# A change to a kernel

A Trainium2 kernel in Tile for eight cores. Each change is traced through the code before it is run; then its result is given, and at the end why.

## The inputs

From the reference program:

~~~python
D_MODEL = 1024
BATCH = 1
SEQ = 1024
DEPTH = 1
CHUNK = 128
SG_HEADS = 8
SG_WIDTH = D_MODEL
SG_HEAD_DIM = SG_WIDTH // SG_HEADS
CV_WIDTH = D_MODEL
CV_K = 31
FFN_DIM = 2816
FFN_K = 3
EPS = 1e-6
IN_COLS = 2 * SG_WIDTH + 2 * CV_WIDTH + 2 * D_MODEL
kernel_name = "hybrid_gmlp_conformer_convffn_encoder"
_drawn_inputs = setup_float32
def setup_float32(seed: int = 0) -> dict:
    key = jax.random.key(0)
    ks = jax.random.split(key, 20)
    f32 = jnp.float32
    L, D = DEPTH, D_MODEL
    def nrm(k, shape, scale):
        return jax.random.normal(k, shape, f32) * scale
    return {
        "x": jax.random.normal(ks[0], (BATCH, SEQ, D), f32),
        "norm1_g": 1.0 + nrm(ks[1], (L, D), 0.02),
        "w_in": nrm(ks[2], (L, D, IN_COLS), D ** -0.5),
        "sg_ln_g": 1.0 + nrm(ks[3], (L, SG_WIDTH), 0.02),
        "sg_ln_b": nrm(ks[4], (L, SG_WIDTH), 0.02),
        "sg_w": nrm(ks[5], (L, SG_HEADS, CHUNK, CHUNK), CHUNK ** -0.5),
        "sg_b": 1.0 + nrm(ks[6], (L, SG_HEADS, CHUNK), 0.1),
        "w_a_out": nrm(ks[7], (L, SG_WIDTH, D), SG_WIDTH ** -0.5),
        "cv_dw_w": nrm(ks[8], (L, CV_K, CV_WIDTH), CV_K ** -0.5),
        "cv_dw_b": nrm(ks[9], (L, CV_WIDTH), 0.02),
        "cv_ln_g": 1.0 + nrm(ks[10], (L, CV_WIDTH), 0.02),
        "cv_ln_b": nrm(ks[11], (L, CV_WIDTH), 0.02),
        "w_b_out": nrm(ks[12], (L, CV_WIDTH, D), CV_WIDTH ** -0.5),
        "w_o": nrm(ks[13], (L, D, D), D ** -0.5),
        "norm2_g": 1.0 + nrm(ks[14], (L, D), 0.02),
        "w_up": nrm(ks[15], (L, D, 2 * FFN_DIM), D ** -0.5),
        "ffn_dw_w": nrm(ks[16], (L, FFN_K, FFN_DIM), FFN_K ** -0.5),
        "ffn_dw_b": nrm(ks[17], (L, FFN_DIM), 0.02),
        "w_down": nrm(ks[18], (L, FFN_DIM, D), FFN_DIM ** -0.5),
        "final_g": 1.0 + nrm(ks[19], (D,), 0.02),
    }
def setup_float32(seed=0):
    import zlib
    import numpy as np
    out = dict(_drawn_inputs(seed))
    spreads = {}
    factors = {'norm1_g': 3.482,
     'sg_ln_g': 8.0,
     'sg_ln_b': 8.0,
     'cv_dw_b': 18.937,
     'cv_ln_g': 62.352,
     'cv_ln_b': 64.0,
     'norm2_g': 12.288,
     'ffn_dw_b': 16.894,
     'final_g': 8.047,
     'sg_b': 3.819}
    for name, (base, spread) in spreads.items():
        noise = np.random.default_rng([zlib.crc32(name.encode()), seed]).standard_normal(out[name].shape)
        drawn = base * np.exp(spread * noise) if base else spread * noise
        out[name] = __import__('jax').numpy.asarray(drawn.astype(out[name].dtype))
    for name, factor in factors.items():
        out[name] = (out[name] * factor).astype(out[name].dtype)
    return out
def setup_inputs():
    return {k: jnp.asarray(v).astype(jnp.bfloat16) for k, v in setup_float32(0).items()}
~~~

## The kernel

This version passes the check below. Lines that stand in the diff are not repeated here, as marked.

~~~python
from contextlib import ExitStack
import concourse.bass as bass
import concourse.tile as tile
from concourse import mybir
from concourse.masks import make_identity
BF = mybir.dt.bfloat16
F32 = mybir.dt.float32
ACT = mybir.ActivationFunctionType
OP = mybir.AluOpType
ALL = ("core_a", "core_b", "hbm")
GROUPS = [list(range(8))]
P = 128
EPS = 1e-6
MB = [128, 128, 96]
def input_shard_spec():
    return {
        "cv_dw_w": (None, None, ALL),
        "cv_dw_b": (None, ALL),
        "ffn_dw_w": (None, None, ALL),
        "ffn_dw_b": (None, ALL),
        "x": (None, ALL, None),
    }
def kernel(tc: tile.TileContext, ins: dict, outs: list) -> None:
    nc = tc.nc
    out = outs[0]
    V, A, G, PE, SP = nc.vector, nc.scalar, nc.gpsimd, nc.tensor, nc.sync
    pid = SP.partition_id()
    with ExitStack() as ctx:
# ... lines 29 to 36 stand in the diff
            return ov.tile(list(shape), dt, name=name, offset=int(kb * 1024))
# ... lines 38 to 71 stand in the diff
        SP.dma_start(out=sgw[:], in_=ins["sg_w"][0].rearrange("h i j -> i h j"))
        sgb = T([1, 1024], BF, "sgb")
        SP.dma_start(out=sgb[:], in_=ins["sg_b"][0].rearrange("h i -> (h i)").unsqueeze(0))
        gB, bB = O([P, 1024], BF, "gB", 22.5), O([P, 1024], BF, "bB", 24.5)
        SP.dma_start(out=gB[:], in_=ins["sg_ln_g"].broadcast_to([P, 1024]))
        SP.dma_start(out=bB[:], in_=ins["sg_ln_b"].broadcast_to([P, 1024]))
        cg, cb, g2 = (T([P, 8], BF, n) for n in ("cg", "cb", "g2"))
        for t, n in ((cg, "cv_ln_g"), (cb, "cv_ln_b"), (g2, "norm2_g")):
            SP.dma_start(out=t[:], in_=ins[n][0].rearrange("(k p) -> p k", p=P))
        wa, wb, wo = (T([P, 8, 1024], BF, n) for n in ("wa", "wb", "wo"))
        def load_rows(w, name):
            v = ins[name][0].rearrange("(r p) c -> p r c", p=P)
# ... lines 84 to 157 stand in the diff
                s = sems.pop()
                n = cc.remote_dma_broadcast_einops(dst, src, remote_sem=s, **kw)
                cc.wait_inc(s, n, acquire=[dst])
            def a2a(dst, src):
                send(dst, src, rearrange="R p S f -> S p R f")
            def ag(dst, src):
                send(dst, src, repeat="R p f -> S p R f")
            def rstd(ssq, n):
                t = rot.tile([P, 1], F32, name="rs_t")
                if n == 2:
                    G.tensor_scalar(t[:], ssq[:, 0:1], ssq[:, 1:2], EPS, OP.add, OP.add)
                else:
                    G.tensor_scalar(t[:], ssq[:, 0:1], EPS, None, OP.add)
# ... lines 171 to 210 stand in the diff
                    PE.matmul(
                        pm[:].rearrange("p (r t) -> p r t", r=4),
                        win_ag[:, k, gi, :],
                        nr[:, t * 4 : (t + 1) * 4, k, :],
# ... lines 215 to 235 stand in the diff
                    PE.matmul(pm[:], nr[:, c, k, :], w[:, k, :], start=(k == 0), stop=(k == 7))
# ... lines 237 to 243 stand in the diff
                pc = MM()
                for i in range(8):
                    for b in range(4):
                        PE.matmul(
                            pc[32 * b : 32 * b + 32, :],
                            cw[:, b * 8 + i, :],
                            X[:, b, i + t * 512 : i + t * 512 + 512],
                            start=(i == 0),
                            stop=(i == 7),
                            tile_position=(0, 32 * b),
                        )
                sl = slice(t * 4, t * 4 + 4)
                pv = pc[:].rearrange("p (s t) -> p s t", s=4)
                A.activation(csend[:, sl, :], pv, ACT.Identity, bias=cvb[:, 0:1])
# ... lines 258 to 265 stand in the diff
                PE.matmul(pstat[:, s, 1:2], csq[:, s, :], ones[:, 0:1], start=True, stop=True)
# ... lines 267 to 277 stand in the diff
                V.bn_stats(st[:, i, :], vr[:, 1024 + i * 512 : 1536 + i * 512])
            V.bn_aggr(mv[:], st[:])
            rv = rstd(mv[:, 1:2], 1)
            vn = T([P, 1024], BF, "vn")
# ... lines 282 to 287 stand in the diff
                for j in range(4):
                    h = i * 4 + j
                    o = pm[:, j * P : (j + 1) * P]
# ... lines 291 to 323 stand in the diff
            V.tensor_tensor(sm[:, 2:3], sm[:, 0:1], sm[:, 0:1], OP.mult)
# ... lines 325 to 339 stand in the diff
                V.tensor_tensor(cn[:, sl, :], cn[:, sl, :], rb[:, 1:2, :].to_broadcast([P, 4, P]), OP.subtract)
                for r in range(q * 4, q * 4 + 4):
                    A.activation(ct[:, r, :], cn[:, r, :], ACT.Tanh, bias=cbh[:, r : r + 1], scale=cgh[:, r : r + 1])
                    V.tensor_scalar(cy[:, r, :], cn[:, r, :], cgh[:, r : r + 1], cbh[:, r : r + 1], OP.mult, OP.add)
                for r in range(q * 4, q * 4 + 4, 2):
# ... lines 345 to 428 stand in the diff
                for i in range(2):
                    for r in range(8):
                        PE.matmul(
                            py[i][:],
                            arecv[b][:m, r, :],
                            wd[b][:m, r, i * 512 : (i + 1) * 512],
                            start=(b == 0 and r == 0),
                            stop=(b == 2 and r == 7),
                        )
# ... lines 438 to 450 stand in the diff
~~~

## The check

Each version is built for the chip and then run in the instruction-level simulator with its race detector on. The run must end, and the outputs must be finite and agree with the reference within bounds. A version can fail by a data race, a semaphore race, a deadlock, NaN or inf, wrong values, a read of memory that it has not written, or a refusal by the build. The simulator fills memory that was never written with NaN and refuses most reads of bytes that still belong to an earlier tile. Tile gives a tile its slot at its first write; tiles of one tag take their slots in the order in which the code first writes them, while other ready work may be reordered; a deadlock over slots is found when the kernel is built. The race detector takes semaphore waits and drains, with what follows from them, as order. Queue order serves between TensorE's matmuls and transposes, except in the row-tile case below; on another engine it does not order a compute instruction's write after an earlier compute instruction's read, whatever the distance. It also counts as data races, when nothing orders them, two engines on one PSUM bank and 32-partition quadrant, reads included; two matmuls from different row tiles of one tiling mode into one bank and quadrant; and two Pool instructions in which different Q7 cores both read or both write the same 16 partitions, the cores being counted from each operand's start partition. A wait on an engine's compute instruction covers its earlier compute instructions. Most reads of SBUF or PSUM bytes last written under another tensor's name are refused, padding included.

## Change 1, to the kernel above

~~~diff
--- before.py
+++ after.py
@@ -29,8 +29,8 @@
         sb = ctx.enter_context(tc.sbuf_pool(name="sb", bufs=1))
         ov = ctx.enter_context(tc.sbuf_pool(name="ov", bufs=1))
         rot = ctx.enter_context(tc.sbuf_pool(name="rot", bufs=2))
-        ps = ctx.enter_context(tc.psum_pool(name="ps", bufs=7))
-        pst = ctx.enter_context(tc.psum_pool(name="pst", bufs=1))
+        ps = ctx.enter_context(tc.psum_pool(name="ps", bufs=6))
+        pst = ctx.enter_context(tc.psum_pool(name="pst", bufs=2))
         def T(shape, dt, name):
             return sb.tile(list(shape), dt, name=name)
         def O(shape, dt, name, kb):
@@ -38,34 +38,37 @@
         def MM(shape=(P, 512)):
             return ps.tile(list(shape), F32, tag="mm", name="mm")
         def TP():
-            return pst.tile([P, 8, P], BF, tag="tp", name="tp")
+            return pst.tile([P, 4, P], BF, tag="tp", name="tp")
         nrecv = T([P, 8, 1024], BF, "nrecv")
         uvrecv = T([P, 8, 256], BF, "uvrecv")
         grecv = T([P, 8, 256], BF, "grecv")
         crecv = T([P, 8, P], BF, "crecv")
         srecv = T([P, 8, 2], F32, "srecv")
+        r1c = T([P, 8, 1], F32, "r1c")
+        rrow = T([1, 8, 2, P], BF, "rrow")
         arecv = [T([P, 8, P], BF, f"arecv{b}") for b in range(3)]
-        recvs = [nrecv, uvrecv, grecv, crecv, srecv, *arecv]
+        recvs = [nrecv, uvrecv, grecv, crecv, srecv, r1c, rrow, *arecv]
         w_in = ins["w_in"]
         xo = T([P, 1024], BF, "xo")
         for i in range(2):
             SP.dma_start(out=xo[:, i * 512 : (i + 1) * 512], in_=ins["x"][0, :, i * 512 : (i + 1) * 512])
         g1 = T([P, 8], BF, "g1")
-        A.dma_start(out=g1[:], in_=ins["norm1_g"][0].rearrange("(k p) -> p k", p=P))
+        SP.dma_start(out=g1[:], in_=ins["norm1_g"][0].rearrange("(k p) -> p k", p=P))
         win_ag = O([P, 8, 2, P], BF, "win_ag", 0)
         win_uv = O([P, 8, 256], BF, "win_uv", 4)
         win_gg = O([P, 8, 256], BF, "win_gg", 8)
         def wslice(c0, n, k0, k1):
             return w_in[0, k0 * P : k1 * P, bass.ds(pid * n + c0, n)].rearrange("(k p) c -> p k c", p=P)
-        for gi, c0 in ((1, 3072), (0, 2048)):
-            SP.dma_start(out=win_ag[:, :, gi, :], in_=wslice(c0, 128, 0, 8))
         for k0 in (0, 4):
-            SP.dma_start(out=win_uv[:, k0 : k0 + 4, :], in_=wslice(0, 256, k0, k0 + 4))
+            for gi, c0 in ((1, 3072), (0, 2048)):
+                SP.dma_start(out=win_ag[:, k0 : k0 + 4, gi, :], in_=wslice(c0, 128, k0, k0 + 4))
         taps = T([32, P], BF, "taps")
         G.memset(taps[:], 0.0)
         SP.dma_start(out=taps[0:31, :], in_=ins["cv_dw_w"][0])
         cvb = T([P, 1], BF, "cvb")
         SP.dma_start(out=cvb[:], in_=ins["cv_dw_b"].rearrange("o c -> c o"))
+        for k0 in (0, 4):
+            SP.dma_start(out=win_uv[:, k0 : k0 + 4, :], in_=wslice(0, 256, k0, k0 + 4))
         for k0 in (0, 4):
             SP.dma_start(out=win_gg[:, k0 : k0 + 4, :], in_=wslice(4096, 256, k0, k0 + 4))
         sgw = O([P, 8, P], BF, "sgw", 20.5)
@@ -84,74 +87,28 @@
             for r in range(8):
                 SP.dma_start(out=w[:, r, :], in_=v[:, r, :])
         load_rows(wa, "w_a_out")
-        load_rows(wb, "w_b_out")
-        load_rows(wo, "w_o")
-        wup = T([P, 8, 704], BF, "wup")
-        for k0 in range(0, 8, 2):
-            for i in range(2):
-                SP.dma_start(
-                    out=wup[:, k0 : k0 + 2, i * 352 : (i + 1) * 352],
-                    in_=ins["w_up"][0, k0 * P : (k0 + 2) * P, bass.ds(pid * 352 + i * 2816, 352)].rearrange(
-                        "(k p) c -> p k c", p=P
-                    ),
-                )
-        fw, fb = T([P, 3, 3], BF, "fw"), T([P, 3], BF, "fb")
-        for b in range(3):
-            m = MB[b]
-            SP.dma_start(out=fw[:m, b, :], in_=ins["ffn_dw_w"][0, :, b * P : b * P + m].rearrange("k c -> c k"))
-            SP.dma_start(out=fb[:m, b : b + 1], in_=ins["ffn_dw_b"][:, b * P : b * P + m].rearrange("o c -> c o"))
-        fg = T([P, 1024], BF, "fg")
-        SP.dma_start(out=fg[:], in_=ins["final_g"][:].unsqueeze(0).broadcast_to([P, 1024]))
-        wd = [T([P, 8, 1024], BF, "wd0"), wa, None]
-        wdv = ins["w_down"][0].rearrange("(r f) c -> f r c", r=8)
-        def load_wd(b):
-            for r in range(8):
-                SP.dma_start(out=wd[b][: MB[b], r, :], in_=wdv[b * P : b * P + MB[b], r, :])
-        load_wd(0)
+        warm = T([P, 512], BF, "warm")
+        V.memset(warm[:], 0.0)
+        wact = T([P, 1], F32, "wact")
+        V.memset(wact[:], 0.0)
+        A.activation(wact[:], wact[:], ACT.Gelu_apprx_tanh)
         ident = T([P, P], BF, "ident")
         make_identity(nc, ident[:])
+        mhalf = T([P, 1], F32, "mhalf")
+        G.memset(mhalf[:], -0.5)
+        ones = T([P, P], BF, "ones")
+        G.memset(ones[:], 1.0)
         identf = T([P, P], F32, "identf")
         V.tensor_copy(identf[:], ident[:])
-        ones = T([P, P], BF, "ones")
-        G.memset(ones[:], 1.0)
-        onesf = T([P, P], F32, "onesf")
-        G.memset(onesf[:], 1.0)
         hT = O([P, 1056], BF, "hT", 26.5)
         G.memset(hT[:, 0:15], 0.0)
         G.memset(hT[:, 1039:1056], 0.0)
-        e4 = T([P, 32], BF, "e4")
-        for j in range(4):
-            V.tensor_copy(e4[32 * j : 32 * j + 32, :], ident[32 * j : 32 * j + 32, 32 * j : 32 * j + 32])
-        wsc = MM((P, 4, 8))
-        for b in range(4):
-            for j in range(4):
-                PE.matmul(
-                    wsc[32 * j : 32 * j + 32, b, :],
-                    taps[:, 32 * b : 32 * b + 32],
-                    ident[0:32, 8 * j : 8 * j + 8],
-                    start=True,
-                    stop=True,
-                    tile_position=(0, 32 * j),
-                )
-        cw = T([P, 32, 32], BF, "cw")
-        V.scalar_tensor_tensor(
-            cw[:],
-            e4[:].unsqueeze(1).to_broadcast([P, 32, 32]),
-            0.5,
-            wsc[:].rearrange("p b i -> p (b i)").unsqueeze(2).to_broadcast([P, 32, 32]),
-            OP.mult,
-            OP.mult,
-        )
-        g1f, g2f = T([P, 8], F32, "g1f"), T([P, 8], F32, "g2f")
-        V.tensor_copy(g1f[:], g1[:])
-        G.tensor_copy(g2f[:], g2[:])
-        cgh, cbh = T([P, 8], F32, "cgh"), T([P, 8], F32, "cbh")
-        V.tensor_scalar(cgh[:], cg[:], 0.5, None, OP.mult)
-        V.tensor_scalar(cbh[:], cb[:], 0.5, None, OP.mult)
-        mhalf = T([P, 1], F32, "mhalf")
-        G.memset(mhalf[:], -0.5)
+        def warmup(n):
+            pm = MM()
+            for _ in range(n):
+                PE.matmul(pm[:], warm[:, 0:P], warm[:], start=True, stop=True)
         NAG = 4
-        nsems = 2 * NAG + 4 + 3 + 2
+        nsems = 2 * NAG + 3 + 4 + 3 + 2
         with tc.collective(replica_groups=GROUPS, shared_outs=[t[:] for t in recvs], sems=nsems) as cc:
             sems = list(cc.sems)
             def send(dst, src, **kw):
@@ -171,40 +128,83 @@
                 r = rot.tile([P, 1], F32, name="rs_r")
                 G.tensor_tensor(r[:], t[:], mhalf[:], OP.pow)
                 return r
-            def sumsq(src, dst, eng):
-                if eng is A:
-                    junk = rot.tile([P, 512], BF, name="junk")
-                    A.activation(junk[:], src, ACT.Square, scale=1.0 / 32, accum_out=dst)
-                else:
-                    junk = rot.tile([P, 512], BF, name="junkv")
-                    V.scalar_tensor_tensor(junk[:], src, 1.0 / 1024, src, OP.mult, OP.mult, accum_out=dst)
-            def norm_T_ag(src, ssq, g, nn, nsend):
-                r = rstd(ssq, 2)
-                V.tensor_scalar(nn[:, 0:512], src[:, 0:512], r[:], None, OP.mult)
-                A.activation(nn[:, 512:1024], src[:, 512:1024], ACT.Copy, scale=r[:])
+            def sumsq(src, dst):
+                junk = rot.tile([P, 512], BF, name="junk")
+                A.activation(junk[:], src, ACT.Square, scale=1.0 / 32, accum_out=dst)
+            nsend = T([P, 8, P], BF, "nsend")
+            nfl = nsend[:].rearrange("p a b -> p (a b)")
+            def transposes(src, h):
                 tp = TP()
-                for k in range(8):
-                    PE.transpose(tp[:, k, :], nn[:, k * P : (k + 1) * P], ident[:])
-                for q in range(NAG):
-                    for k in range(q * 8 // NAG, (q + 1) * 8 // NAG):
-                        if k % 2 == 0:
-                            V.tensor_scalar(nsend[:, k, :], tp[:, k, :], g[:, k : k + 1], None, OP.mult)
-                        else:
-                            A.activation(nsend[:, k, :], tp[:, k, :], ACT.Copy, scale=g[:, k : k + 1])
-                    sl = slice(q * 1024 // NAG, (q + 1) * 1024 // NAG)
-                    ag(nrecv[:, :, sl], nsend[:].rearrange("p a b -> p (a b)")[:, sl])
+                for k in range(4):
+                    PE.transpose(tp[:, k, :], src[:, (h * 4 + k) * P : (h * 4 + k + 1) * P], ident[:])
+                return tp
+            def send_T(src, g, h):
+                tp = transposes(src, h)
+                n = NAG // 2
+                w = 4 // n
+                for q in range(n):
+                    k0 = h * 4 + q * w
+                    V.tensor_tensor(
+                        nsend[:, k0 : k0 + w, :],
+                        tp[:, q * w : (q + 1) * w, :],
+                        g[:, k0 : k0 + w].unsqueeze(2).to_broadcast([P, w, P]),
+                        OP.mult,
+                    )
+                    sl = slice(k0 * P, (k0 + w) * P)
+                    ag(nrecv[:, :, sl], nfl[:, sl])
+            def send_row(r, dst):
+                pr = MM((1, P))
+                PE.matmul(pr[:], r[:], identf[:], start=True, stop=True)
+                rs = rot.tile([1, 2, P], BF, name="rs_row")
+                V.tensor_copy(rs[:, 0, :], pr[:])
+                V.tensor_tensor(rs[:, 1, :], pr[:], rs[:, 0, :], OP.subtract)
+                ag(dst[:].rearrange("o r a t -> o r (a t)"), rs[:].rearrange("o a t -> o (a t)"))
+            Rb = T([P, 1024], F32, "Rb")
+            def bcast_row(row):
+                for t in range(2):
+                    pr = MM()
+                    for a in range(2):
+                        PE.matmul(
+                            pr[:].rearrange("p (r t) -> p r t", r=4),
+                            ones[0:1, :],
+                            row[:, t * 4 : (t + 1) * 4, a, :],
+                            start=(a == 0),
+                            stop=(a == 1),
+                        )
+                    A.copy(Rb[:, t * 512 : (t + 1) * 512], pr[:])
             nr = nrecv[:].rearrange("p r (k t) -> p r k t", k=8)
+            warmup(6)
+            for h in range(2):
+                send_T(xo, g1, h)
             ss1 = T([P, 2], F32, "ss1")
-            sumsq(xo[:, 0:512], ss1[:, 0:1], V)
-            sumsq(xo[:, 512:1024], ss1[:, 1:2], A)
-            nn = T([P, 1024], BF, "nn")
-            nsend = T([P, 8, P], BF, "nsend")
-            norm_T_ag(xo, ss1, g1f, nn, nsend)
-            wsT = O([P, 8, P], BF, "wsT", 28.75)
-            tp = TP()
-            for h in range(8):
-                PE.transpose(tp[:, h, :], sgw[:, h, :], ident[:])
-            V.tensor_copy(wsT[:], tp[:])
+            for i in range(2):
+                sumsq(xo[:, i * 512 : (i + 1) * 512], ss1[:, i : i + 1])
+            r1 = rstd(ss1, 2)
+            send_row(r1, rrow)
+            ag(r1c[:], r1[:])
+            wsc = MM((P, 4, 8))
+            for b in range(4):
+                for j in range(4):
+                    PE.matmul(
+                        wsc[32 * j : 32 * j + 32, b, :],
+                        taps[:, 32 * b : 32 * b + 32],
+                        ident[0:32, 8 * j : 8 * j + 8],
+                        start=True,
+                        stop=True,
+                        tile_position=(0, 32 * j),
+                    )
+            e4 = T([P, 32], BF, "e4")
+            for j in range(4):
+                G.tensor_copy(e4[32 * j : 32 * j + 32, :], ident[32 * j : 32 * j + 32, 32 * j : 32 * j + 32])
+            cw = T([P, 32, 32], BF, "cw")
+            V.scalar_tensor_tensor(
+                cw[:],
+                e4[:].unsqueeze(1).to_broadcast([P, 32, 32]),
+                0.5,
+                wsc[:].rearrange("p b i -> p (b i)").unsqueeze(2).to_broadcast([P, 32, 32]),
+                OP.mult,
+                OP.mult,
+            )
             acc = {(gi, t): MM() for t in range(2) for gi in (1, 0)}
             for k in range(8):
                 for (gi, t), pm in acc.items():
@@ -215,21 +215,64 @@
                         start=(k == 0),
                         stop=(k == 7),
                     )
+                if k == 3:
+                    bcast_row(rrow)
             X = O([P, 4, 1032], BF, "X", 12)
             for t in range(2):
+                sl = slice(t * 512, (t + 1) * 512)
+                gr = rot.tile([P, 512], F32, name="f4", bufs=4)
+                V.tensor_tensor(gr[:], acc[1, t][:], Rb[:, sl], OP.mult)
+                ar = rot.tile([P, 512], F32, name="f4", bufs=4)
+                V.tensor_tensor(ar[:], acc[0, t][:], Rb[:, sl], OP.mult)
                 tg = rot.tile([P, 512], BF, name="tg")
-                A.activation(tg[:], acc[1, t][:], ACT.Tanh, scale=0.5)
+                A.activation(tg[:], gr[:], ACT.Tanh, scale=0.5)
                 V.scalar_tensor_tensor(
-                    hT[:, 15 + t * 512 : 15 + (t + 1) * 512], tg[:], 1.0, acc[0, t][:], OP.add, OP.mult
+                    hT[:, 15 + t * 512 : 15 + (t + 1) * 512], tg[:], 1.0, ar[:], OP.add, OP.mult
                 )
-            hv = hT[:]
             for j in range(4):
                 for b in range(4):
-                    eng = G if (j + b) % 2 else A
-                    eng.dma_start(
+                    SP.dma_start(
                         out=X[32 * j : 32 * j + 32, b, 0:1031],
                         in_=hT[32 * b : 32 * b + 32, 8 * j : 8 * j + 1031],
                     )
+            load_rows(wb, "w_b_out")
+            load_rows(wo, "w_o")
+            wup = T([P, 8, 704], BF, "wup")
+            for k0 in range(0, 8, 2):
+                for i in range(2):
+                    SP.dma_start(
+                        out=wup[:, k0 : k0 + 2, i * 352 : (i + 1) * 352],
+                        in_=ins["w_up"][0, k0 * P : (k0 + 2) * P, bass.ds(pid * 352 + i * 2816, 352)].rearrange(
+                            "(k p) c -> p k c", p=P
+                        ),
+                    )
+            fw, fb = T([P, 3, 3], BF, "fw"), T([P, 3], BF, "fb")
+            G.memset(fw[:, 2, :], 0.0)
+            G.memset(fb[:, 2:3], 0.0)
+            for b in range(3):
+                m = MB[b]
+                SP.dma_start(out=fw[:m, b, :], in_=ins["ffn_dw_w"][0, :, b * P : b * P + m].rearrange("k c -> c k"))
+                SP.dma_start(out=fb[:m, b : b + 1], in_=ins["ffn_dw_b"][:, b * P : b * P + m].rearrange("o c -> c o"))
+            fg = T([P, 1024], BF, "fg")
+            SP.dma_start(out=fg[:], in_=ins["final_g"][:].unsqueeze(0).broadcast_to([P, 1024]))
+            wd = [T([P, 8, 1024], BF, "wd0"), wa, None]
+            wdv = ins["w_down"][0].rearrange("(r f) c -> f r c", r=8)
+            def load_wd(b):
+                for r in range(8):
+                    SP.dma_start(out=wd[b][: MB[b], r, :], in_=wdv[b * P : b * P + MB[b], r, :])
+            load_wd(0)
+            wsT = O([P, 8, P], BF, "wsT", 28.75)
+            for h in range(2):
+                tp = TP()
+                for k in range(4):
+                    PE.transpose(tp[:, k, :], sgw[:, h * 4 + k, :], ident[:])
+                V.tensor_copy(wsT[:, h * 4 : h * 4 + 4, :], tp[:])
+            fwf, fbf = T([P, 3, 3], F32, "fwf"), T([P, 3], F32, "fbf")
+            cgh, cbh = T([P, 8], F32, "cgh"), T([P, 8], F32, "cbh")
+            V.tensor_scalar(cgh[:], cg[:], 0.5, None, OP.mult)
+            V.tensor_scalar(cbh[:], cb[:], 0.5, None, OP.mult)
+            r1h = T([P, 8], F32, "r1h")
+            V.tensor_scalar(r1h[:], r1c[:, :, 0], 0.5, None, OP.mult)
             def natural(w, c):
                 pm = MM((P, 256))
                 for k in range(8):
@@ -237,7 +280,7 @@
                 return pm
             uvsend = O([P, 8, 256], BF, "uvsend", 30.75)
             for c in range(8):
-                A.activation(uvsend[:, c, :], natural(win_uv, c)[:], ACT.Gelu_apprx_tanh)
+                A.activation(uvsend[:, c, :], natural(win_uv, c)[:], ACT.Gelu_apprx_tanh, scale=r1c[:, c, :])
             a2a(uvrecv[:], uvsend[:])
             csend, csq = T([P, 8, P], BF, "csend"), T([P, 8, P], BF, "csq")
             for t in range(2):
@@ -258,8 +301,9 @@
                 V.tensor_tensor(csq[:, sl, :], csend[:, sl, :], csend[:, sl, :], OP.mult)
             a2a(crecv[:], csend[:])
             gsend = T([P, 8, 256], BF, "gsend")
-            for c in range(4):
-                A.activation(gsend[:, c, :], natural(win_gg, c)[:], ACT.Tanh, scale=0.5)
+            def gate(c):
+                A.activation(gsend[:, c, :], natural(win_gg, c)[:], ACT.Tanh, scale=r1h[:, c : c + 1])
+            gate(0)
             pstat = MM((P, 8, 2))
             for s in range(8):
                 PE.matmul(pstat[:, s, 0:1], csend[:, s, :], ones[:, 0:1], start=True, stop=True)
@@ -267,11 +311,9 @@
             ssend = T([P, 8, 2], F32, "ssend")
             V.tensor_copy(ssend[:], pstat[:])
             a2a(srecv[:], ssend[:])
-            for c in range(4, 8):
-                A.activation(gsend[:, c, :], natural(win_gg, c)[:], ACT.Tanh, scale=0.5)
-            a2a(grecv[:], gsend[:])
-            wd[2] = O([P, 8, 1024], BF, "wd2", 0)
-            load_wd(2)
+            gate(1)
+            gate(2)
+            gate(3)
             st, mv = T([P, 2, 6], F32, "st"), T([P, 2], F32, "mv")
             vr = uvrecv[:].rearrange("p a b -> p (a b)")
             for i in range(2):
@@ -282,6 +324,8 @@
             V.tensor_scalar(vn[:], vr[:, 1024:2048], mv[:, 0:1], rv[:], OP.subtract, OP.mult)
             V.tensor_tensor(vn[:], vn[:], gB[:], OP.mult)
             V.tensor_tensor(vn[:], vn[:], bB[:], OP.add)
+            gate(4)
+            gate(5)
             sgu = T([P, 1024], BF, "sgu")
             for i in range(2):
                 pm = MM()
@@ -291,33 +335,6 @@
                     PE.matmul(o, wsT[:, h, :], vn[:, h * P : (h + 1) * P], start=True, stop=False)
                     PE.matmul(o, sgb[:, h * P : (h + 1) * P], ones[0:1, :], start=False, stop=True)
                 V.tensor_tensor(sgu[:, i * 512 : (i + 1) * 512], vr[:, i * 512 : (i + 1) * 512], pm[:], OP.mult)
-            def transpose8(src, dst):
-                tp = TP()
-                for r in range(8):
-                    PE.transpose(tp[:, r, :], src[:, r * P : (r + 1) * P], ident[:])
-                V.tensor_copy(dst[:, 0:4, :], tp[:, 0:4, :])
-                A.copy(dst[:, 4:8, :], tp[:, 4:8, :])
-            sguT = T([P, 8, P], BF, "sguT")
-            transpose8(sgu, sguT)
-            def rowmm(lhs, w):
-                res = []
-                for i in range(2):
-                    pm = MM()
-                    for r in range(8):
-                        PE.matmul(pm[:], lhs[:, r, :], w[:, r, i * 512 : (i + 1) * 512], start=(r == 0), stop=(r == 7))
-                    res.append(pm)
-                return res
-            m1 = O([P, 1024], F32, "m1", 20.5)
-            for i, pm in enumerate(rowmm(sguT, wa)):
-                V.scalar_tensor_tensor(
-                    m1[:, i * 512 : (i + 1) * 512].rearrange("p (r c) -> p r c", r=2),
-                    grecv[:, i * 2 : (i + 1) * 2, :],
-                    1.0,
-                    pm[:].rearrange("p (r c) -> p r c", r=2),
-                    OP.add,
-                    OP.mult,
-                )
-            load_wd(1)
             tot, sm = T([P, 2], F32, "tot"), T([P, 4], F32, "sm")
             V.tensor_reduce(tot[:], srecv[:].rearrange("p r f -> p f r"), mybir.AxisListType.X, OP.add)
             V.tensor_scalar(sm[:, 0:2], tot[:], 1.0 / 1024, None, OP.mult)
@@ -325,15 +342,46 @@
             V.tensor_tensor(sm[:, 3:4], sm[:, 1:2], sm[:, 2:3], OP.subtract)
             V.tensor_scalar(sm[:, 3:4], sm[:, 3:4], 0.0, None, OP.max)
             rc = rstd(sm[:, 3:4], 1)
+            gate(6)
+            gate(7)
+            a2a(grecv[:], gsend[:])
+            wd[2] = O([P, 8, 1024], BF, "wd2", 0)
+            load_wd(2)
+            def evac(tp, dst, h, eng=V):
+                if eng is A:
+                    A.copy(dst[:, h * 4 : h * 4 + 4, :], tp[:])
+                else:
+                    V.tensor_copy(dst[:, h * 4 : h * 4 + 4, :], tp[:])
+            sguT = T([P, 8, P], BF, "sguT")
+            for h in range(2):
+                evac(transposes(sgu, h), sguT, h, A)
             dgs = T([P, 2, P], F32, "dgs")
             V.tensor_scalar(dgs[:, 0, :], identf[:], rc[:], None, OP.mult)
             V.tensor_scalar(dgs[:, 1, :], dgs[:, 0, :], sm[:, 0:1], None, OP.mult)
+            onesf = T([P, P], F32, "onesf")
+            G.memset(onesf[:], 1.0)
             pb = MM((P, 2, P))
             PE.matmul(pb[:], onesf[:], dgs[:], start=True, stop=True)
             rb = T([P, 2, P], BF, "rb")
             V.tensor_copy(rb[:], pb[:])
+            def rowmm(lhs, w, i):
+                pm = MM()
+                for r in range(8):
+                    PE.matmul(pm[:], lhs[:, r, :], w[:, r, i * 512 : (i + 1) * 512], start=(r == 0), stop=(r == 7))
+                return pm
+            def gated(pm, i, first, dst):
+                V.scalar_tensor_tensor(
+                    dst.rearrange("p (r c) -> p r c", r=2),
+                    grecv[:, first + i * 2 : first + (i + 1) * 2, :],
+                    1.0,
+                    pm[:].rearrange("p (r c) -> p r c", r=2),
+                    OP.add,
+                    OP.mult,
+                )
+            pya = [rowmm(sguT, wa, i) for i in range(2)]
+            load_wd(1)
             cn, ct, cy = (O([P, 8, P], BF, n, kb) for n, kb in (("cn", 26.5), ("ct", 28.75), ("cy", 30.75)))
-            sT = T([P, 8, P], BF, "sT")
+            sT = csq
             for q in range(2):
                 sl = slice(q * 4, q * 4 + 4)
                 V.tensor_tensor(cn[:, sl, :], crecv[:, sl, :], rb[:, 0:1, :].to_broadcast([P, 4, P]), OP.mult)
@@ -345,84 +393,103 @@
                     V.scalar_tensor_tensor(
                         sT[:, r : r + 2, :], ct[:, r : r + 2, :], 1.0, cy[:, r : r + 2, :], OP.add, OP.mult
                     )
-            pms = [MM(), MM()]
-            for r in range(8):
-                for i in range(2):
+            m1 = O([P, 1024], F32, "m1", 20.5)
+            mg = vn
+            mT = sguT
+            for i in range(2):
+                gated(pya[i], i, 0, m1[:, i * 512 : (i + 1) * 512])
+            pyb = [rowmm(sT, wb, i) for i in range(2)]
+            pho = [MM(), MM()]
+            def wo_mm(i, h):
+                for r in range(h * 4, h * 4 + 4):
                     PE.matmul(
-                        pms[i][:], sT[:, r, :], wb[:, r, i * 512 : (i + 1) * 512], start=(r == 0), stop=(r == 7)
-                    )
-            mg = T([P, 1024], BF, "mg")
-            for i, pm in enumerate(pms):
+                        pho[i][:], mT[:, r, :], wo[:, r, i * 512 : (i + 1) * 512], start=(r == 0), stop=(r == 7)
+                    )
+            for i in range(2):
                 sl = slice(i * 512, (i + 1) * 512)
-                m2 = rot.tile([P, 512], F32, name="m2")
-                V.scalar_tensor_tensor(
-                    m2[:].rearrange("p (r c) -> p r c", r=2),
-                    grecv[:, 4 + i * 2 : 6 + i * 2, :],
-                    1.0,
-                    pm[:].rearrange("p (r c) -> p r c", r=2),
-                    OP.add,
+                m2 = rot.tile([P, 512], F32, name="f4", bufs=4)
+                gated(pyb[i], i, 4, m2[:])
+                V.tensor_tensor(mg[:, sl], m2[:], m1[:, sl], OP.add)
+                evac(transposes(mg, i), mT, i, A)
+                if i == 0:
+                    wo_mm(0, 0)
+                    wo_mm(1, 0)
+            hh = O([P, 1024], F32, "hh", 26.5)
+            hb = sgu
+            ss2 = T([P, 2], F32, "ss2")
+            wo_mm(0, 1)
+            wo_mm(1, 1)
+            for i in range(2):
+                sl = slice(i * 512, (i + 1) * 512)
+                V.scalar_tensor_tensor(hb[:, sl], pho[i][:], 0.5, xo[:, sl], OP.mult, OP.add)
+                send_T(hb, g2, i)
+                V.scalar_tensor_tensor(hh[:, sl], pho[i][:], 0.5, xo[:, sl], OP.mult, OP.add)
+                sumsq(hh[:, sl], ss2[:, i : i + 1])
+            r2 = rstd(ss2, 2)
+            r2k = T([P, 1], F32, "r2k")
+            G.tensor_copy(r2k[:], r2[:])
+            send_row(r2k, rrow)
+            V.tensor_copy(fwf[:], fw[:])
+            V.tensor_copy(fbf[:], fb[:])
+            def up(accs, c0, ks, hook=None):
+                for k in ks:
+                    for (b, t), pm in accs.items():
+                        m = MB[b]
+                        PE.matmul(
+                            pm[:m].rearrange("p (r t) -> p r t", r=4),
+                            wup[:, k, c0 + b * P : c0 + b * P + m],
+                            nr[:, t * 4 : (t + 1) * 4, k, :],
+                            start=(k == 0),
+                            stop=(k == 7),
+                        )
+            gT = [O([P, 1026], BF, f"gT{b}", 34.75 + 2.25 * b) for b in range(3)]
+            for b in range(3):
+                G.memset(gT[b][:, 0:1], 0.0)
+                G.memset(gT[b][:, 1025:1026], 0.0)
+            def gate_out(accs):
+                for (b, t), pm in accs.items():
+                    m = MB[b]
+                    sl = slice(t * 512, (t + 1) * 512)
+                    V.tensor_tensor(gT[b][:m, 1 + t * 512 : 1 + (t + 1) * 512], pm[:m], Rb[:m, sl], OP.mult)
+            g01 = {(b, t): MM() for b in range(2) for t in range(2)}
+            up(g01, 0, range(0, 6))
+            bcast_row(rrow)
+            up(g01, 0, range(6, 8))
+            gate_out(g01)
+            asends = [rot.tile([P, 8, P], BF, name="asend", bufs=3) for b in range(3)]
+            def conv_val(b, t):
+                m = MB[b]
+                o = t * 512
+                ac = rot.tile([P, 512], F32, name="f4", bufs=4)
+                A.activation(
+                    ac[:m],
+                    gT[b][:m, 1 + o : 513 + o],
+                    ACT.Identity,
+                    bias=fbf[:m, b : b + 1],
+                    scale=fwf[:m, b, 1:2],
+                )
+                V.scalar_tensor_tensor(ac[:m], gT[b][:m, o : 512 + o], fwf[:m, b, 0:1], ac[:m], OP.mult, OP.add)
+                V.scalar_tensor_tensor(ac[:m], gT[b][:m, 2 + o : 514 + o], fwf[:m, b, 2:3], ac[:m], OP.mult, OP.add)
+                ge = rot.tile([P, 512], BF, name="tg")
+                A.activation(ge[:m], ac[:m], ACT.Gelu_apprx_tanh)
+                pv = {(b, t): MM()}
+                up(pv, 352, range(8))
+                V.tensor_tensor(
+                    asends[b][:m, t * 4 : (t + 1) * 4, :],
+                    ge[:m].rearrange("p (s t) -> p s t", s=4),
+                    pv[b, t][:m].rearrange("p (s t) -> p s t", s=4),
                     OP.mult,
                 )
-                V.tensor_tensor(mg[:, sl], m2[:], m1[:, sl], OP.add)
-            mT = sguT
-            transpose8(mg, mT)
-            hh = O([P, 1024], F32, "hh", 26.5)
-            ss2 = T([P, 2], F32, "ss2")
-            for i, pm in enumerate(rowmm(mT, wo)):
-                sl = slice(i * 512, (i + 1) * 512)
-                V.scalar_tensor_tensor(hh[:, sl], pm[:], 0.5, xo[:, sl], OP.mult, OP.add)
-                sumsq(hh[:, sl], ss2[:, i : i + 1], A if i == 0 else V)
-            norm_T_ag(hh, ss2, g2f, nn, nsend)
-            def upmm(c0, m, t):
-                pm = MM()
-                for k in range(8):
-                    PE.matmul(
-                        pm[:m].rearrange("p (r t) -> p r t", r=4),
-                        wup[:, k, c0 : c0 + m],
-                        nr[:, t * 4 : (t + 1) * 4, k, :],
-                        start=(k == 0),
-                        stop=(k == 7),
-                    )
-                return pm
-            gacc = {(b, t): MM() for b in range(3) for t in range(2)}
-            for k in range(8):
-                for (b, t), pm in gacc.items():
-                    m = MB[b]
-                    PE.matmul(
-                        pm[:m].rearrange("p (r t) -> p r t", r=4),
-                        wup[:, k, b * P : b * P + m],
-                        nr[:, t * 4 : (t + 1) * 4, k, :],
-                        start=(k == 0),
-                        stop=(k == 7),
-                    )
-            gT = [O([P, 1026], BF, f"gT{b}", 34.75 + 2.25 * b) for b in range(3)]
-            for b in range(3):
-                m = MB[b]
-                G.memset(gT[b][:, 0:1], 0.0)
-                G.memset(gT[b][:, 1025:1026], 0.0)
+            conv_val(0, 0)
+            conv_val(0, 1)
+            a2a(arecv[0][:], asends[0][:])
+            g2t = {(2, t): MM() for t in range(2)}
+            up(g2t, 0, range(8))
+            gate_out(g2t)
+            for b in (1, 2):
                 for t in range(2):
-                    A.copy(gT[b][:m, 1 + t * 512 : 1 + (t + 1) * 512], gacc[b, t][:m])
-            for b in range(3):
-                m = MB[b]
-                asend = rot.tile([P, 8, P], BF, name="asend", bufs=3)
-                for t in range(2):
-                    ac = rot.tile([P, 512], F32, name="ac")
-                    o = t * 512
-                    V.tensor_scalar(
-                        ac[:m], gT[b][:m, 1 + o : 513 + o], fw[:m, b, 1:2], fb[:m, b : b + 1], OP.mult, OP.add
-                    )
-                    V.scalar_tensor_tensor(ac[:m], gT[b][:m, o : 512 + o], fw[:m, b, 0:1], ac[:m], OP.mult, OP.add)
-                    V.scalar_tensor_tensor(ac[:m], gT[b][:m, 2 + o : 514 + o], fw[:m, b, 2:3], ac[:m], OP.mult, OP.add)
-                    ge = rot.tile([P, 512], BF, name="ge")
-                    A.activation(ge[:m], ac[:m], ACT.Gelu_apprx_tanh)
-                    pv = upmm(352 + b * P, m, t)
-                    V.tensor_tensor(
-                        asend[:m, t * 4 : (t + 1) * 4, :],
-                        ge[:m].rearrange("p (s t) -> p s t", s=4),
-                        pv[:m].rearrange("p (s t) -> p s t", s=4),
-                        OP.mult,
-                    )
-                a2a(arecv[b][:m], asend[:m])
+                    conv_val(b, t)
+                a2a(arecv[b][: MB[b]], asends[b][: MB[b]])
             py = [MM(), MM()]
             for b in range(3):
                 m = MB[b]
@@ -438,13 +505,11 @@
             ss3 = T([P, 2], F32, "ss3")
             for i in range(2):
                 sl = slice(i * 512, (i + 1) * 512)
-                V.tensor_tensor(hh[:, sl], py[i][:], hh[:, sl], OP.add)
-                sumsq(hh[:, sl], ss3[:, i : i + 1], A if i == 0 else V)
+                V.scalar_tensor_tensor(hh[:, sl], py[i][:], r2k[:], hh[:, sl], OP.mult, OP.add)
+                sumsq(hh[:, sl], ss3[:, i : i + 1])
             r3 = rstd(ss3, 2)
-            osend = nsend
-            of = osend[:].rearrange("p a b -> p (a b)")
             for i in range(2):
                 sl = slice(i * 512, (i + 1) * 512)
-                V.scalar_tensor_tensor(of[:, sl], hh[:, sl], r3[:], fg[:, sl], OP.mult, OP.mult)
-                ag(nrecv[:, :, sl], of[:, sl])
+                V.scalar_tensor_tensor(nfl[:, sl], hh[:, sl], r3[:], fg[:, sl], OP.mult, OP.mult)
+                ag(nrecv[:, :, sl], nfl[:, sl])
                 SP.dma_start(out=out[0, :, sl].rearrange("(r p) d -> p r d", p=P), in_=nrecv[:, :, sl])
~~~

### Trace

**Step 1. Hunks in order.**
- Pools: `ps` 7→6, `pst` 1→2. `TP` becomes `[P, 4, P]`.
- New receive buffers `r1c` and `rrow`, both in `recvs`.
- Loads are reordered on SP. `wb`, `wo`, `wup`, `fw`, `fg` and `wd0` load after the X copies.
- `warm`, `wact` and `warmup` are added. `e4` moves from `V` to `G`. `nsems` changes.
- `norm_T_ag` becomes `send_T`, `send_row` and `bcast_row`. The row scale is applied later, through `Rb`, `r1c`, `r1h` and `r2k`.
- Gates are interleaved. `sT = csq`, `mg = vn`, `mT = sguT`, `hb = sgu`.
- The FFN is split into `g01`, `g2t` and `conv_val`. The final residual uses `r2k`.

**Step 2. Does the semaphore list suffice?** `nsems = 2*4+3+4+3+2` is 20. `send_T` runs twice per round with two `ag` each, giving 8 over both rounds. `send_row` twice plus `ag(r1c...)` gives 3. The a2a calls for uv, c, s and g give 4, `arecv` 3, the final loop 2. The sum is 20, so `sems.pop()` never runs dry.

**Step 3. PSUM banks and slots.** `ps` takes six banks; a `tp` tile is 4·128·2 = 1024 B padded to one bank, twice: eight in all. First writes of `mm`: warm 0, row 1, wsc 2, acc 3, 4, 5, 0, then the two `bcast_row` tiles need 1 and 2. Slot 1 frees after `rs` is copied and slot 2 after `cw`; neither needs `acc`. Middle: `pya` 2, `pyb` 2, `pho` 2 is six live, and `pya` frees through `m1`, which waits only on `grecv`. Last: `g01` holds four and `bcast_row` two, again six, with `pho` freed by `hh`. No slot cycle appears.

**Step 4. Can a peer overwrite `nrecv` or `rrow` too early?** Round 2 sends `hb`, which needs `pho`, `mT`, then `m2` from `grecv` and `sT` from `crecv`. `grecv` follows every peer's eight gates, because each send reads the whole `gsend`, so their `win_gg` reads are over. `crecv` follows each peer's conv, hence its `hT`, `acc` and `Rb`, hence its read of `rrow`. Round 3 needs all `arecv`, which follow every `up` and the second `bcast_row`. The data chain orders all three.

**Step 5. Arithmetic of the deferred scale.** `send_row` computes r.T @ identf, a `[1, 128]` row, and splits it into bf16 high and remainder; the subtract has one PSUM input only. `bcast_row` sums both parts, `a=0` starting and `a=1` stopping. Column block r of `Rb` is core r's tokens, as in `nr[:, t*4:(t+1)*4, k, :]`. `natural(w, c)` has core c's tokens on partitions, and `r1c[:, c, :]` matches. In the FFN the gate gets `Rb`, while the value branch gets `r2k[:]` after the down projection, on own tokens. A row factor commutes with it.

**Step 6. New names: who writes first?** `fwf` copies all of `fw`; block 2 has rows 96–127 set by `G.memset(fw[:, 2, :], 0.0)`, and `fb` likewise. `warm` is memset. `gT[2]` is used only to `:m`. `csq`, `vn`, `sguT` and `sgu` keep their own tile names and are wholly rewritten before the new reads.

**Step 7. Overlay and rotating slots.** `wd2` covers 0–16 KiB, over the three `win_*` tiles and part of X; it is created after gate 7 and the conv. `hh` at 26.5–30.5 covers `cn` and part of `ct`, whose last use feeds `sT`. `m1` covers `sgw` and `gB`, both spent before. `rs_r` has two slots: r1, rv, rc, r2, r3. `rc` takes r1's slot after the r1c send, an accessor of that tile. Growth (Rb 4, rrow 4, warm 1, rs_row 1 KiB) is balanced by `nn`, `sT`, `mg`, `junkv` and `ge`.

**Step 8. SP order.** X copies stand before `load_rows(wb...)` in the code, though those loads do not depend on `hT` and may be reordered ahead. `hT` needs only `win_ag`, taps and receives, all issued earlier. `load_wd(2)` and `load_wd(1)` wait on readers that need no later SP load.

**Step 9. The `e4` copies on the Pool engine.** The line is `G.tensor_copy(e4[32 * j : 32 * j + 32, :], ident[32 * j : 32 * j + 32, ...])`. The check counts cores from the operand's start partition.
- j=0: cores 0 and 1 on partitions 0–31, the same cores as in a full-height instruction.
- j=1: cores 0 and 1 on partitions 32–63. A full-height Pool instruction uses cores 2 and 3 there.
- j=3: cores 0 and 1 on 96–127, against cores 6 and 7.

Among the four copies the partitions are disjoint. The neighbours remain: are they ordered by a wait?

Written order puts `rstd(ss1, 2)` before: `G.tensor_tensor(r[:], t[:], mhalf[:], OP.pow)` reads and writes all 128 partitions. `e4` shares no tile with `r`, `t` or `mhalf`, so no dependency yields a wait. Core 2 of the pow and core 0 of j=1 then both read and both write partitions 32–47.

**Step 10. Could the schedule remove the conflict?** `e4` needs only `ident`, so it may issue before `rstd`. Its wait on `ident` covers only work up to `make_identity`. The later `G.memset(ones...)` and `G.memset(hT[:, 1039:1056], 0.0)` write all 128 partitions with no tile in common. The `rstd` after it waits on ScalarE's sums, which do not follow `e4`. So either placement leaves a full-height neighbour. The Trainium skill's GPSIMD page says consecutive Pool instructions are no barrier between the Q7 cores, and asks for a semaphore wait where one reads what a different core wrote. In the old code these copies ran on `V`, and the printed Pool compute instructions start at partition 0. Whether the builder adds a wait here by itself is not shown; its dependencies are described as tile accesses.

**Step 11. Remaining places.** `wsc` still uses one row tile with four column tiles. The `send_T` multiply has one PSUM input. Pool touches no PSUM: `r2k` and `r2` are SBUF.

**Step 12. Weighing.** Counts, slots, cross-core reuse and arithmetic close. The one line that does not close is the offset `e4` copy on Pool next to full-height Pool work without a wait, on either order. The forecast is a data race, with doubt only about unseen ordering by the builder.

Verdict before the run: it fails with a data race (chance of passing: 36 in 100).

### Result

The version passed the check.

## Why change 1 passed

A near version read memory that it had not written, or went out of bounds:

~~~text
concourse.bass_interp.WorkerFailure: Worker process crashed during simulation: 1 (exit code 1), 2 (exit code 1), 3 (exit code 1), 4 (exit code 1), 5 (exit code 1), 6 (exit code 1), 7 (exit code 1), 8 (exit code 1)
Worker 1 raised RuntimeError: Attempt to read data for sbuf tensor fw_362 (id: 58) accessed memory that's partially uninitialized
(The other workers' errors are in this exception's `raised`, and on stderr.)
~~~

From that version to this one:

~~~diff
--- before.py
+++ after.py
@@ -248,4 +248,6 @@
                     )
             fw, fb = T([P, 3, 3], BF, "fw"), T([P, 3], BF, "fb")
+            G.memset(fw[:, 2, :], 0.0)
+            G.memset(fb[:, 2:3], 0.0)
             for b in range(3):
                 m = MB[b]
~~~

The easiest place to break is the reader of `fw`. Before the change, the FFN read only `fw[:m, b, ...]` and `fb[:m, b : b + 1]`, so the rows no DMA fills were never touched. The change adds `V.tensor_copy(fwf[:], fw[:])` and `V.tensor_copy(fbf[:], fb[:])`, which read all 128 partitions of all three blocks. `MB = [128, 128, 96]`, and the loads write `fw[:m, b, :]`, so in block 2 partitions 96 to 127 (32 rows) have no loader.

`G.memset(fw[:, 2, :], 0.0)` and `G.memset(fb[:, 2:3], 0.0)` fill that block. They stand before the loads, and Tile tracks the overlapping writes, so the weights land over rows 0 to 95 and zeros remain below. Later uses, such as `fwf[:m, b, 1:2]`, never take the zeros.

The near version differs by these two lines alone. Its message names `fw_362` as "partially uninitialized", which fits a whole-tile copy. The message names no instruction, but after the change `V.tensor_copy(fwf[:], fw[:])` is the only line that reads `fw`. `fb` has the same gap; the run stopped at `fw`, so its failure was not run. The deciding rule, that a `V.tensor_copy` may not read never-written memory, comes from the check and the message.

On a chip. No chip run of this version is shown, and a pass in the simulator leaves that open.

The trace in hindsight. Steps 9 and 10 went wrong. They took `G.tensor_copy(e4[32 * j : 32 * j + 32, :], ...)` beside full-height Pool work and concluded that "either placement leaves a full-height neighbour" without a wait. The core count itself is sound and the hazard is real. What was assumed is the missing order: no shared tile was taken to mean no wait. Step 10 conceded that a wait by the builder "is not shown", yet step 12 let the forecast rest on its absence. The kernel writes no compute semaphores and leaves them all to Tile, so the printed code could not establish that absence. The run reports no race; it does not show what ordered those accesses, or whether the pairs were counted.

Step 6 had closed the real risk correctly, with the row range and both memsets, but named the `fw` and `fb` fill as only one item among several. Step 2's 20 semaphores recount correctly. No second fault was named.

To carry over. When a change replaces reads sliced to `:m` by a copy of the whole tile, check which rows the loads leave unwritten and what fills them first. A Pool core conflict is a finding only when the missing order is also shown.
